# A change to a kernel

A Trainium2 kernel in raw Bass. Each change is traced through the code before it is run; then its result is given, and at the end why.

## The inputs

From the reference program:

~~~python
D_MODEL = 1024
BATCH = 1
SEQ = 512
DEPTH = 2
GRID_W = 64
CTX_LEN = 256
EPS = 1e-6
POOL_WINDOWS = (2, 4, 8, 16)
POOL_GROUPS = len(POOL_WINDOWS)
POOL_GROUP_DIM = D_MODEL // 8
POOL_WIDTH = POOL_GROUPS * POOL_GROUP_DIM
SGU_HEADS = 4
SGU_HEAD_DIM = D_MODEL // 8
SGU_WIDTH = SGU_HEADS * SGU_HEAD_DIM
CHUNK = 128
AB_IN = 2 * POOL_WIDTH + 3 * SGU_WIDTH
AB_MIX = POOL_WIDTH + SGU_WIDTH
FNET_HEADS = 4
FNET_HEAD_DIM = D_MODEL // 8
FNET_WIDTH = FNET_HEADS * FNET_HEAD_DIM
MLA_HEADS = 8
QK_NOPE = 64
QK_ROPE = 32
V_DIM = 64
Q_LORA = D_MODEL // 4
KV_LORA = D_MODEL // 8
MLA_WIDTH = MLA_HEADS * V_DIM
CD_IN = 2 * FNET_WIDTH + Q_LORA + KV_LORA + QK_ROPE + MLA_WIDTH
CD_MIX = FNET_WIDTH + MLA_WIDTH
ROPE_AXIS = QK_ROPE // 2
ROPE_BASE = 10000.0
Q_BLOCK = 128
ALPHA = (2 * DEPTH) ** 0.25
BETA = (8 * DEPTH) ** -0.25
N_EVEN = (DEPTH + 1) // 2
N_ODD = DEPTH // 2
DEPTH_2 = 1
MEM_LEN = 256
NEG_INF = -1e30
CONV_WIDTH = 512
CONV_KERNEL = 31
NSA_HEADS = 8
def setup_inputs(seed=0):
    out = dict(first_inputs(seed))
    for name, value in second_inputs(seed + 1).items():
        if name != "x":
            out[name + "_2"] = value
    return out
def setup_inputs(seed=0):
    import zlib
    import numpy as np
    out = dict(_drawn_inputs(seed))
    spreads = {}
    factors = {'ctx': 8.0,
     'c_ctx': 8.0,
     'ab_b_mod': 8.0,
     'ab_pool_scale': 8.0,
     'ab_sgu_b': 8.0,
     'ab_ln_b': 5.016,
     'cd_b_mod': 8.0,
     'cd_q_norm': 8.0,
     'cd_kv_norm': 8.0,
     'cd_w_q_up': 8.0,
     'cd_w_kv_up': 4.739,
     'cd_ln_b': 4.885,
     'mix_norm_g_2': 6.101,
     'conv_dw_b_2': 3.562,
     'conv_ln_g_2': 6.211,
     'conv_ln_b_2': 7.481,
     'cmp_pos_2': 8.0,
     'cmp_b1_2': 8.0,
     'cmp_b2_2': 8.0,
     'mem_q_norm_g_2': 8.0,
     'mem_kv_norm_g_2': 8.0,
     'peer_norm_g_2': 8.0,
     'peer_w_q_2': 4.14,
     'peer_sub_keys_2': 4.157,
     'peer_u_2': 4.603,
     'peer_v_2': 4.144,
     'final_norm_g_2': 2.823}
    for name, (base, spread) in spreads.items():
        noise = np.random.default_rng([zlib.crc32(name.encode()), seed]).standard_normal(out[name].shape)
        drawn = base * np.exp(spread * noise) if base else spread * noise
        out[name] = __import__('jax').numpy.asarray(drawn.astype(out[name].dtype))
    for name, factor in factors.items():
        out[name] = (out[name] * factor).astype(out[name].dtype)
    return out
~~~

## The kernel

This version passes the check below. Parts that the changes do not touch are left out, as marked.

~~~python
import numpy as np
import concourse.bass as bass
from concourse import mybir
from contextlib import ExitStack
D, L, LC, P = 1024, 512, 256, 128
T = L + LC
KC = D // P
EPS = 1e-6
ALPHA = 4 ** 0.25
NEG = -1e30
SEGS = [(0, L), (L, LC)]
POOL_WINDOWS = (2, 4, 8, 16)
# ... lines 13 to 15 left out
RING = 3
# ... lines 17 to 19 left out
HL = L // 2
# ... lines 21 to 23 left out
BLOCKS = [("ab_mod", 4), ("ab_in", 5), ("ab_gate", 2), ("cd_mod_lo", 3), ("ab_out", 2), ("cd_mod_hi", 3), ("cd_in", 4), ("cd_out", 2), ("mem_k_lo", 1), ("in2", 5),
          ("mem_k_hi", 1), ("mem_v_lo", 1), ("out2", 2), ("mem_v_hi", 1), ("mem_q", 2), ("mem_o", 2), ("peer_q", 4)]
N_BLOCKS = sum(n for _, n in BLOCKS)
# ... lines 27 to 32 stand in the diff
             ("cmp_b1", 2), ("cmp_b2", 1), ("inv_freq", 1), ("cmp_valid", 1), ("iota16", 16)]
N_VEC = sum(n for _, n in VEC_SIZES)
# ... lines 35 to 41 stand in the diff
    for b in range(27, 80):
        if b // 8 % 2 == 1 and done < 8 * KC:
# ... lines 44 to 48 left out
MEM_O_AT = mem_o_steps()
MEM_O_END = [min(b for b, (_, last) in MEM_O_AT.items() if last >= KC * (c + 1)) for c in range(8)]
# ... lines 51 to 57 left out
ROW_BEFORE = [max([k for k in range(i) if ROW_PLACE[k] == ROW_PLACE[i]], default=None) for i in range(N_ROWS)]
ROW_USE = [ROW_PLACE[:i + 1].count(ROW_PLACE[i]) for i in range(N_ROWS)]
class Jobs:
# ... lines 61 to 63 left out
    def take(self, bank):
        self.uses[bank] += 1
        return bank, self.uses[bank]
    def turn(self, n, avoid=()):
        out = []
        for _ in range(n):
            while self.next in avoid:
                self.next = (self.next + 1) % 8
            out.append(self.take(self.next))
            self.next = (self.next + 1) % 8
        return out
    def align(self):
        self.next = 0
def build(nc, a, out):
# ... lines 78 to 84 left out
    with ctx:
        def sem(name):
            return ctx.enter_context(nc.semaphore(name))
# ... lines 88 to 95 left out
        def area(kb, *shape, dt=None):
            n = int(np.prod(shape))
            v = arena[:, int(kb * KB):int(kb * KB) + n]
            if dt is not None:
                v = v.bitcast(dt)
            if len(shape) == 2:
                v = v.rearrange("p (a b) -> p a b", b=shape[1])
            elif len(shape) == 3:
                v = v.rearrange("p (a b c) -> p a b c", b=shape[1], c=shape[2])
            elif len(shape) == 4:
                v = v.rearrange("p (a b c d) -> p a b c d", b=shape[1], c=shape[2], d=shape[3])
            return v
# ... lines 108 to 111 left out
        def vc(name, i=0, n=1):
            return vec[:, vcol[name] + i:vcol[name] + i + n]
        scol = [0]
        def sm(n):
# ... lines 116 to 122 stand in the diff
        A_tok = area(96, 6, 512)
        V_tok = area(108, 6, 512)
# ... lines 125 to 136 left out
        MODR_AB = area(144, 2 * D)
        MODR_GATE = area(191, D)
        MODR_CD = area(96, 3 * D)
# ... lines 140 to 189 left out
        RS2 = area(185, L)
# ... lines 191 to 199 left out
        POSI = area(188, L, dt=i32)
        MEMT = X[:, :, L:T]
# ... lines 202 to 207 stand in the diff
        MPT = area(164, 2, 2, HL)
        RSM = area(192, LC)
# ... lines 210 to 217 stand in the diff
        SUBK = area(152, 16, P)
        PQ = area(168, 4, HL)
        S4 = area(172, 4, 256)
        SQB = area(32, 4, HL)
        SUMA = area(168, HL)
        SUMB = area(36, HL)
        VARB = area(37, HL)
        TMPB = area(38, HL)
        RSB = area(39, HL)
# ... lines 227 to 229 left out
        ROW = [area(kb, 2 * D) for kb in ROW_KB]
        FING = HNT[1]
        JUNK = HNT[0]
        LAST_G = HNT[2]
# ... lines 234 to 278 left out
        last_var = sm(1)
# ... lines 280 to 286 stand in the diff
            lora_sq lora_ready k_rope_ready p_max p_ready pt_used nsa_const_loaded pos_loaded angles cos_sin rooted
            uc_ready conv_pad conv_tap conv_y cmp_exp cmp_ready cmp_pt_used mix_conv
            mem_loaded mem_sq mem_ready subk_loaded fin_loaded idx_ready select_step topk_max topk_exp u_dotted
            gelu_done wgt_ready diag_ready y_full y_free fin_sq fin_sqrt fin_ready
            out_stored pq_full pq_used mem_o_used xb_ready chunks_summed last_sum last_sq last_root last_gain sgu_biased ug_biased row_used p_exp cmp_shifted mask_loaded""".split()
        S = {n: sem(n) for n in names}
        row_full = [sem(f"row_full{i}") for i in range(len(ROW_KB))]
        def bank(j, n=512, lo=0, p0=0, p1=P):
            return psum[p0:p1, j[0] * 512 + lo:j[0] * 512 + lo + n]
        def claim(pe, j):
            if j[1] > 1:
                pe.wait_ge(bank_free[j[0]], j[1] - 1)
        def done(ins, j):
            ins.then_inc(bank_full[j[0]], 1)
        def full(eng, j):
            eng.wait_ge(bank_full[j[0]], j[1])
        def freed(ins, j):
            ins.then_inc(bank_free[j[0]], 1)
        def read_out(eng, jobs):
            last = {}
            for b, n in jobs:
                last[b] = max(n, last.get(b, 0))
            for b, n in last.items():
                eng.wait_ge(bank_free[b], n)
        J = Jobs()
# ... lines 312 to 358 left out
        j_mk = J.turn(1)
# ... lines 360 to 383 left out
        for hh in range(8):
            if hh % 2 == 0:
                j_o2[hh // 2] = J.take(6 + (hh // 2) % 2)
            j_cs[hh] = J.take(5)
            j_cpt[hh] = J.take(5)
            if hh == 5:
                j_ln_cv_var = J.take(5)
            for m in range(8):
                j_s2[8 * hh + m] = J.take((8 * hh + m) % 2)
                j_pt2[8 * hh + m] = J.take(3 + (8 * hh + m) % 2)
        j_mk += [J.take(2) for _ in range(4)]
        j_mv = [J.take(2)]
        j_ln_cv = [[J.take(2)], [j_ln_cv_var]]
        j_mv += [J.take(2)]
        J.align()
# ... lines 399 to 417 stand in the diff
            j_sc.append(J.take(4))
        j_s3.append([J.take(5) for _ in range(4)])
        j_pt3.append([J.take(6) for _ in range(4)])
        j_o3.append([J.take(7) for _ in range(4)])
        j_mo.append([J.take(5 + c % 2) for c in range(8)])
        j_rms_pe.append(J.take(7))
        j_tx.append([J.take(k) for k in (5, 6, 5, 6)])
        j_th.append([J.take(k) for k in (7, 5, 6, 7)])
        first_block, at = {}, 0
        for name, n in BLOCKS:
            first_block[name] = at
# ... lines 429 to 431 left out
        def _(sp):
            sp.dma_start(vec[:, :], a["vec"]).then_inc(S["small_loaded"], 16)
            sp.dma_start(rows[:, :], a["rows"]).then_inc(S["small_loaded"], 16)
            sp.dma_start(ident[:, :], a["ident"]).then_inc(S["small_loaded"], 16)
# ... lines 436 to 453 stand in the diff
            for m in range(6, 8):
                load_queries(m)
            for t in range(3):
                sp.wait_ge(S["fin_ready"], t + 1)
                sp.dma_start(out[t * P:(t + 1) * P, :], HTT[t][:, :]).then_inc(S["out_stored"], 16)
            sp.wait_ge(S["fin_ready"], 5)
            sp.dma_start(out[3 * P:4 * P, :], HTT[3][:, :]).then_inc(S["out_stored"], 16)
            sp.wait_ge(S["out_stored"], 64)
        @block.tensor
        def _(pe):
            mm = nc.tensor.matmul
            def weights(name, i):
                b = first_block[name] + i
                slot = BLOCK_SLOT[b]
                pe.wait_ge(w_full[slot], 16 * BLOCK_SLOT[:b + 1].count(slot))
                return slots[slot]
            def feat(j, w, src, lo, n, m=P, ready=None):
                claim(pe, j)
                kc = KC
                for k in range(kc):
                    if ready is not None:
                        pe.wait_ge(S["h_ready"], ready + k + 1)
                    ins = mm(bank(j, n, p1=m), w[:, k, 0:m], src[:, k, lo:lo + n], start=(k == 0), stop=(k == kc - 1))
                done(ins, j)
# ... lines 478 to 493 left out
            def release_block(job):
                pe.wait_ge(bank_full[job[0]], job[1])
                pe.sem_inc(S["w_used"], 1)
# ... lines 497 to 581 left out
            for s, (lo, n) in enumerate(SEGS):
                if s == 1:
                    pe.wait_ge(S["h_ready"], 16)
# ... lines 585 to 845 left out
            for i in range(64):
# ... lines 847 to 857 left out
                if i == 41:
                    norm_sum(j_ln_cv[1][0], SQ2, 0, L, 4, S["squared"], 32)
# ... lines 860 to 866 left out
            output("out2", j_out2, MIX3, SEGS[:1])
# ... lines 868 to 883 stand in the diff
                                 start=(c == 0), stop=(c == 1))
                done(ins, j)
            def transpose3(s, h):
                j = j_pt3[s][h]
                claim(pe, j)
                pe.wait_ge(S["p_ready"], N1 + 64 + 2 * (4 * s + h + 1))
                for kt in range(2):
                    for qt in range(2):
                        ins = nc.tensor.transpose(bank(j, P, kt * HL + qt * P), MP[:, h % 2, qt, kt * P:(kt + 1) * P], ident[:, :])
                done(ins, j)
            def values3(s, h):
                j = j_o3[s][h]
                claim(pe, j)
                read_out(pe, [j_pt3[s][h]])
                for c in range(2):
                    for kt in range(2):
# ... lines 900 to 915 stand in the diff
                    w = weights("mem_o", c // 4)
# ... lines 917 to 922 stand in the diff
                        if s == 1 and c % 4 == 3:
                            pe.wait_ge(bank_full[j[0]], j[1])
                            pe.sem_inc(S["mem_o_used"], 1)
            mem_o_step(0, 0, 8 * KC)
            chunk_sum(j_rms_pe[0], SUMA[:, :], HL, 40)
            def token_major(job, src, m0, t):
                claim(pe, job)
                for m in range(4):
                    ins = nc.tensor.transpose(bank(job, P, m * P), src[:, m0 + m, t * P:(t + 1) * P], ident[:, :])
                done(ins, job)
            def query_steps(hp, first, last):
                s, m = hp // 8, hp // 2
                pe.wait_ge(S["pq_full"], 16 * (m + 1))
                j = j_pq[hp]
                for n in range(first, last):
                    p, k = divmod(n, KC)
# ... lines 939 to 945 stand in the diff
                    if hp % 2 == 1:
                        pe.wait_ge(bank_full[j[0]], j[1])
                        pe.sem_inc(S["pq_used"], 1)
            def key_scores(hp):
                read_out(pe, [j_pq[hp]])
                j = j_sc[hp]
                claim(pe, j)
                for m in range(4):
                    t, p = divmod(m, 2)
                    ins = mm(bank(j, P, m * P), PQ[:, 2 * (hp % 2) + p, t * P:(t + 1) * P], SUBK[:, 2 * (hp % 8) + p, :],
                             start=True, stop=True)
                done(ins, j)
            def weighted_rows(b):
                for i in BATCHES[b]:
# ... lines 960 to 968 left out
                    for q in range(2):
                        ins = mm(bank(j_y[t][q]), DIAG[i % 4], ROW[ROW_PLACE[i]][:, D + 512 * q:D + 512 * q + 512],
# ... lines 971 to 978 left out
            def second_half(b):
                for h in range(4):
                    if b == ATT_AT[h]:
                        scores3(1, h)
                    if b == ATT_AT[h] + 4:
                        transpose3(1, h)
# ... lines 985 to 992 stand in the diff
                    chunk_sum(j_rms_pe[1], SUMB[:, :], HL, 48)
                if e + 5 <= b < e + 9:
                    t, q = divmod(b - e - 5, 2)
# ... lines 996 to 1012 stand in the diff
                for q, b in enumerate(ITEM_BATCHES[n]):
                    weighted_rows(b)
                    if n % 2 == 0 and n // 2 + 2 < HEADS2:
                        query_steps(n // 2 + 2, 2 * q, 2 * q + 2)
                    if n % 2 == 1 and q == 2 and n // 2 + 2 < HEADS2:
                        key_scores(n // 2 + 2)
                    second_half(b)
        @block.scalar
        def _(act):
            fn = nc.scalar.activation
            def copy_out(j, dst, n=512, func=ACT.Copy, p0=0, p1=P, free=True, lo=0):
                full(act, j)
                ins = fn(dst, bank(j, n, lo, p0, p1), func)
                if free:
                    freed(ins, j)
# ... lines 1028 to 1032 left out
            fn(cond[:, :, :].rearrange("p k s -> p (k s)"), vc("cond", 0, 16), ACT.Silu).then_inc(S["cond_ready"], 1)
            for b in range(4):
                modulation_rows_out(j_mod_ab_rows[b], b, MODR_AB)
            act.wait_ge(S["inputs_loaded"], 16)
# ... lines 1037 to 1043 left out
            for k in range(KC):
                fn(X[:, k, :], X[:, k, :], ACT.Copy, scale=ALPHA).then_inc(S["x_scaled"], 1)
# ... lines 1046 to 1053 left out
            fn(sgu_rstd[:, :], mv[:, :, 1], ACT.Sqrt, bias=eps_col[:, :]).then_inc(S["sgu_sqrt"], 1)
# ... lines 1055 to 1059 left out
            def squares(dst, src, lo, n, kc, ready=None, r0=0):
                for k in range(kc):
                    if ready is not None:
                        act.wait_ge(ready, r0 + k + 1)
                    fn(dst[:, k, lo:lo + n], src[:, k, lo:lo + n], ACT.Square).then_inc(S["squared"], 1)
            def root(j, dst, n):
                read_out(act, [j])
                fn(dst, NEWTON[:, 0:n], ACT.Abs_reciprocal_sqrt).then_inc(S["rooted"], 1)
# ... lines 1068 to 1077 left out
            def modulated(s, lo, n):
                for k in range(KC):
                    act.wait_ge(S["scaled"], KC * s + k + 1)
                    fn(H[:, k, lo:lo + n], X[:, k, lo:lo + n], ACT.Identity, bias=fold_b[:, k, s:s + 1],
                       scale=fold_g[:, k, s:s + 1]).then_inc(S["h_ready"], 1)
# ... lines 1083 to 1091 left out
            for c in range(2):
                fn(CQSQ[c][:, :], CQ[:, c, :], ACT.Square).then_inc(S["lora_sq"], 1)
            fn(LSQ[:, :], CKV[:, :], ACT.Square).then_inc(S["lora_sq"], 1)
            act.wait_ge(S["mem_loaded"], 16)
            for k in range(KC):
                fn(MEMSQ[:, k, :], MEMT[:, k, :], ACT.Square).then_inc(S["mem_sq"], 1)
# ... lines 1098 to 1139 left out
            fn(SIN[:, :], ANG[:, :], ACT.Sin).then_inc(S["cos_sin"], 1)
            act.wait_ge(S["angles"], 2)
            fn(COS[:, :], ANK[:, :], ACT.Sin).then_inc(S["cos_sin"], 1)
# ... lines 1143 to 1145 left out
            for k in range(KC):
                act.wait_ge(S["scaled"], 16 + k + 1)
                fn(SQ[:, k, 0:L], X[:, k, 0:L], ACT.Square, bias=vc("cd_ln_b", k), scale=vc("cd_ln_g", k))\
                    .then_inc(S["squared"], 1)
# ... lines 1150 to 1178 left out
            def cmp_exp(hh):
                act.wait_ge(S["cmp_shifted"], hh + 1)
                fn(PC[:, :, 0:N_CMP], PC[:, :, 0:N_CMP], ACT.Exp, scale=0.125).then_inc(S["cmp_exp"], 1)
# ... lines 1182 to 1199 left out
            for i in range(65):
# ... lines 1201 to 1208 left out
                if i in (12, 16, 20, 24):
                    copy_out(j_mk[i // 4 + 1], MK[:, i // 4 + 1, :], LC)
                if i == 37:
                    squares(SQ2, CACC, 0, L, 4, S["centered"], 24)
                if i == 43:
                    root(j_ln_cv[1][0], RS2[:, :], L)
                if i in (32, 50):
                    copy_out(j_mv[i // 50], MV[:, i // 50, 0:512])
                if i == 49:
                    for c in range(4):
                        act.wait_ge(S["scaled"], 24 + c + 1)
                        fn(CACC[:, c, :], CACC[:, c, :], ACT.Silu, bias=vc("conv_ln_b", c), scale=vc("conv_ln_g", c))\
                            .then_inc(S["mix_conv"], 1)
# ... lines 1222 to 1233 stand in the diff
                act.wait_ge(S["p_max"], N1 + 64 + 4 * s + h + 1)
                for qt in range(2):
                    ins = fn(MP[:, h % 2, qt, :], bank(j, LC, LC * qt), ACT.Exp, bias=nmx[:, c + qt:c + qt + 1], scale=0.0625,
                             accum_out=rsum[:, c + qt:c + qt + 1])
                freed(ins, j)
            def transposed3(s, h):
                copy_out(j_pt3[s][h], MPT[:, h % 2, :, :].rearrange("p a b -> p (a b)"))
            def values_out(s, h):
# ... lines 1242 to 1258 stand in the diff
                if hp >= 2:
                    act.wait_ge(S["select_step"], (2 * (hp - 2) + 1) * SELECT_STEPS + 1)
                copy_out(j_sc[hp], S4[:, 2 * (hp % 2):2 * (hp % 2) + 2, :].rearrange("p a b -> p (a b)"))
            def topk_exp(n):
                act.wait_ge(S["topk_max"], n + 1)
                fn(gexp[:, :], best[:, :], ACT.Exp, bias=nbest[:, :], accum_out=gsum[:, :]).then_inc(S["topk_exp"], 1)
            def activate(b):
# ... lines 1266 to 1268 left out
                fn(x, x, ACT.Gelu_apprx_tanh).then_inc(S["gelu_done"], 1)
            def diagonals(b):
                act.wait_ge(S["wgt_ready"], b + 1)
                for i in BATCHES[b]:
# ... lines 1273 to 1275 left out
                    fn(DIAG[i % 4], ident[:, :], ACT.Copy, scale=GATES[:, n, e:e + 1]).then_inc(S["diag_ready"], 1)
            def square(t):
                act.wait_ge(S["y_free"], t + 1)
                fn(JUNK[:, :], HTT[t][:, :], ACT.Square, accum_out=fsq[:, t:t + 1]).then_inc(S["fin_sq"], 1)
# ... lines 1280 to 1283 left out
            def second_half(b):
                for h in range(4):
                    if b == ATT_AT[h] + 2:
                        exp3(1, h)
                    if b == ATT_AT[h] + 6:
                        transposed3(1, h)
                    if b == ATT_AT[h] + 9:
                        values_out(1, h)
                for c in range(8):
                    if b == MEM_O_END[c] + 3:
# ... lines 1294 to 1296 left out
                        fn(SQB[:, c % 4, :], XB[:, c, :], ACT.Square).then_inc(S["squared"], 1)
                e = MEM_O_END[7]
                if b == e + 7:
                    read_out(act, [j_rms_pe[1]])
                    fn(RSB[:, :], VARB[:, :], ACT.Abs_reciprocal_sqrt).then_inc(S["rooted"], 1)
                if e + 8 <= b < e + 12:
                    t, q = divmod(b - e - 8, 2)
                    copy_out(j_tx[1][b - e - 8], HTT[2 + t][:, 512 * q:512 * q + 512])
# ... lines 1305 to 1322 stand in the diff
                        for t in range(2):
# ... lines 1324 to 1326 left out
                    if n + 2 < ITEMS and q == 5:
                        topk_exp(n + 2)
                    diagonals(b)
                    if n % 2 == 1 and n // 2 + 2 < HEADS2:
                        if q == 1:
                            query_out(n // 2 + 2)
                        if q == 4:
                            scores_out(n // 2 + 2)
# ... lines 1335 to 1338 left out
            fn(spare_col[:, :], eps_col[:, :], ACT.Abs_reciprocal_sqrt)
            for q in range(2):
                act.wait_ge(S["last_sum"], q + 1)
                fn(JUNK[:, 512 * q:512 * q + 512], HTT[3][:, 512 * q:512 * q + 512], ACT.Square, accum_out=last_sq[:, q:q + 1])\
                    .then_inc(S["last_sq"], 1)
                act.wait_ge(S["last_sq"], q + 1)
                if q == 0:
                    fn(last_var[:, :], last_sq[:, 0:1], ACT.Identity, bias=eps_col[:, :], scale=1.0 / D).then_inc(S["last_root"], 1)
# ... lines 1347 to 1351 left out
            fn(HTT[3][:, 512:D], LAST_G[:, 512:D], ACT.Copy, scale=frt[:, 3:4]).then_inc(S["fin_ready"], 1)
        @block.vector
        def _(dve):
# ... lines 1355 to 1382 left out
            dve.wait_ge(S["inputs_loaded"], 16)
# ... lines 1384 to 1440 left out
            def add_chunk(dst, src, first):
                if summed[0]:
                    dve.wait_ge(S["chunks_summed"], summed[0])
                if first:
                    ins = v.tensor_copy(dst, src)
                else:
                    ins = v.tensor_tensor(dst, dst, src, ALU.add)
                ins.then_inc(S["chunks_summed"], 1)
                summed[0] += 1
# ... lines 1450 to 1458 left out
            counts = {"centered": 0, "rooted": 0, "rstd": 0, "scaled": 0, "h": 0}
            def center(j, buf, lo, n, kc, size):
# ... lines 1461 to 1466 left out
                dve.wait_ge(S["centered"], counts["centered"])
# ... lines 1468 to 1472 left out
            def inverse(rs, n):
                counts["rooted"] += 1
                dve.wait_ge(S["rooted"], counts["rooted"])
                newton(rs, NEWTON[:, 0:n], NEWTON[:, 512:512 + n]).then_inc(S["rstd_ready"], 1)
                counts["rstd"] += 1
                dve.wait_ge(S["rstd_ready"], counts["rstd"])
            def invert(j, rs, size, n=L):
                variance(j, size, n)
                inverse(rs, n)
# ... lines 1482 to 1485 left out
            def rms_apply(rs, gain, src, dst, n, kc=KC):
                for k in range(kc):
                    v.scalar_tensor_tensor(out=dst[:, k, 0:n], in0=src[:, k, 0:n], scalar=vc(gain, k), in1=rs,
                                           op0=ALU.mult, op1=ALU.mult).then_inc(S["h_ready"], 1)
                counts["h"] += kc
# ... lines 1491 to 1509 left out
            for k in range(KC):
                dve.wait_ge(S["h_ready"], k + 1)
# ... lines 1512 to 1603 left out
            for k in range(KC):
                dve.wait_ge(S["squared"], 24 + k + 1)
# ... lines 1606 to 1684 left out
            for i in range(64):
# ... lines 1686 to 1698 left out
                if i % 16 == 3 and i > 3:
                    j = j_o2[i // 16 - 1]
                    full(dve, j)
                    freed(v.tensor_copy(OATT[:, i // 16 - 1, :], bank(j)), j)
# ... lines 1703 to 1707 left out
                if i == 44:
                    inverse(RS2[:, :], L)
                if i == 46:
                    scale(RS2[:, :], CACC, 0, L, 4)
            j = j_o2[3]
            full(dve, j)
            freed(v.tensor_copy(OATT[:, 3, :], bank(j)), j)
            for c in range(8):
                j = j_out2[c]
                full(dve, j)
# ... lines 1718 to 1725 stand in the diff
                full(dve, j)
                link(v.reduce_max(mx[:, c:c + 2], bank(j).rearrange("p (a b) -> p a b", a=2), axis=AX))
                v.tensor_scalar(nmx[:, c:c + 2], mx[:, c:c + 2], -0.0625, None, ALU.mult).then_inc(S["p_max"], 1)
            def normalise3(s, h):
                c = 2 * (h % 4)
                read_out(dve, [j_s3[s][h]])
                link(v.reciprocal(rinv[:, c:c + 2], rsum[:, c:c + 2]))
# ... lines 1733 to 1752 stand in the diff
                        row_max3(1, h)
                    if b == ATT_AT[h] + 3:
                        normalise3(1, h)
                for c in range(8):
                    j = j_mo[1][c]
                    if b == MEM_O_END[c] + 2:
# ... lines 1759 to 1761 left out
                        freed(v.tensor_tensor(XB[:, c, :], bank(j, HL), XB[:, c, :], ALU.add), j)
                    if b == MEM_O_END[c] + 4:
                        dve.wait_ge(S["squared"], 52 + c + 1)
                        add_chunk(SUMB[:, :], SQB[:, c % 4, :], c == 0)
                e = MEM_O_END[7]
                j = j_rms_pe[1]
                if b == e + 6:
                    full(dve, j)
                    freed(v.tensor_scalar(VARB[:, :], bank(j, HL), 1.0 / D, EPS, ALU.mult, ALU.add), j)
                if b == e + 8:
                    counts["rooted"] += 1
                    dve.wait_ge(S["rooted"], counts["rooted"])
                    newton(RSB[:, :], VARB[:, :], TMPB[:, :]).then_inc(S["rstd_ready"], 1)
                    counts["rstd"] += 1
                    dve.wait_ge(S["rstd_ready"], counts["rstd"])
                if e + 9 <= b < e + 11:
                    for k in range(4 * (b - e - 9), 4 * (b - e - 8)):
                        v.scalar_tensor_tensor(out=HB[:, k, :], in0=XB[:, k, :], scalar=vc("peer_g", k), in1=RSB[:, :],
                                               op0=ALU.mult, op1=ALU.mult).then_inc(S["h_ready"], 1)
# ... lines 1781 to 1794 left out
                return x.rearrange("p (o j) -> p o j", o=1).to_broadcast([P, 16, 16])
# ... lines 1796 to 1802 stand in the diff
                    chained(v.tensor_copy(tidf[:, :], tidx[:, :]), n)
# ... lines 1804 to 1811 left out
            def experts(n):
                for p, pf in enumerate((paf, pbf)):
                    chained(v.tensor_tensor(EQ[:, :, :], along_j(pf[:, :]), along_k(vc("iota16", 0, 16)), ALU.is_equal), n)
# ... lines 1815 to 1819 left out
                dve.wait_ge(S["topk_exp"], n + 1)
# ... lines 1821 to 1879 left out
            for q in range(2):
                half = slice(512 * q, 512 * q + 512)
                full(dve, j_y[3][q])
                v.tensor_tensor(HTT[3][:, half], HTT[3][:, half], bank(j_y[3][q]), ALU.add).then_inc(S["last_sum"], 1)
            for q in range(2):
                half = slice(512 * q, 512 * q + 512)
                dve.wait_ge(S["last_sum"], q + 1)
                v.tensor_tensor(LAST_G[:, half], HTT[3][:, half], FING[:, half], ALU.mult).then_inc(S["last_gain"], 1)
# ... lines 1888 to 1893 left out
            v.tensor_scalar(HTT[3][:, 0:512], LAST_G[:, 0:512], frt[:, 3:4], None, ALU.mult).then_inc(S["fin_ready"], 1)
        @block.gpsimd
        def _(pool):
            g = nc.gpsimd
            def load(dst, name, ready):
                pool.dma_start(dst, a[name]).then_inc(S[ready], 16)
# ... lines 1900 to 1923 left out
            load(flat3(DFTL[:, :, :, :]), "dft_l", "fft_const_loaded")
            load(flat2(FNETW[:, :, :]), "fnet_w", "fft_const_loaded")
            pool.wait_ge(S["h_ready"], 16)
# ... lines 1927 to 1932 left out
            load(POSI[:, :], "positions", "pos_loaded")
            for dst, name in ((flat3(CMPW1[:, :, :, :]), "cmp_w1"), (flat2(CMASK[:, :, :]), "cmp_mask"),
                              (RMAT[:, :], "nsa_swap"), (flat2(CMPW2[:, :, :]), "cmp_w2"), (flat2(CPOS[:, :, :]), "cmp_pos")):
                load(dst, name, "nsa_const_loaded")
# ... lines 1937 to 1939 left out
            read_out(pool, j_ca + j_cb)
            for c in range(4):
# ... lines 1942 to 1948 stand in the diff
                g.tensor_copy(XB[:, c, :], X[:, c, HL:L]).then_inc(S["xb_ready"], 1)
            pool.wait_ge(S["xb_ready"], KC)
            read_out(pool, j_tx[0])
            for i in range(N_ROWS):
# ... lines 1953 to 1957 left out
                else:
# ... lines 1959 to 1968 stand in the diff
                g.indirect_dma_start(out=ROW[ROW_PLACE[i]][:, :], out_offset=None, in_=a["peer_uv"],
                                     in_offset=bass.IndirectOffsetOnAxis(ap=IDX[:, n, e:e + 1], axis=0))\
# ... lines 1971 to 2016 left out
def kernel(**inputs):
# ... lines 2018 to 2025 left out
    out2 = i["w_out_2"][0]
# ... lines 2027 to 2093 left out
~~~

## The check

Each version is built for the chip and then run in the instruction-level simulator with its race detector on. The run must end, and the outputs must be finite and agree with the reference within bounds. A version can fail by a data race, a semaphore race, a deadlock, NaN or inf, wrong values, a read of memory that it has not written, or a refusal by the build. The simulator fills memory that was never written with NaN and refuses most reads of bytes that still belong to an earlier tile.

## Change 1, to the kernel above

~~~diff
--- before.py
+++ after.py
@@ -27,6 +27,10 @@
 FIRST_OF_TWO = sum(n for _, n in BLOCKS[:[name for name, _ in BLOCKS].index("cd_out")])
 BLOCK_SLOT = [b if b < 4 else (b - 1) % RING if b < FIRST_OF_TWO else (b - FIRST_OF_TWO + 1) % 2 for b in range(N_BLOCKS)]
 N_RING = N_BLOCKS - 4
+QUERY_SLOT = BLOCK_SLOT[N_RING - 4]
+FREE_SLOT = BLOCK_SLOT[N_RING - 3]
+BLOCK_SLOT[N_RING - 2] = 4
+BLOCK_SLOT[N_RING - 1] = QUERY_SLOT
 VEC_SIZES = [("cond", 16), ("ab_b_mod", 24), ("cd_b_mod", 24), ("pool_scale", 4), ("ab_ln_g", 8), ("ab_ln_b", 8),
              ("cd_ln_g", 8), ("cd_ln_b", 8), ("q_norm", 2), ("kv_norm", 1), ("mix_g", 8), ("memq_g", 8),
              ("memkv_g", 8), ("peer_g", 8), ("conv_w", 4 * TAPS), ("conv_b", 4), ("conv_ln_g", 4), ("conv_ln_b", 4),
@@ -35,7 +39,7 @@
 ITEM_TILE = [2 * (n // 16) + n % 2 for n in range(ITEMS)]
 TILE_FIRST = [min(n for n in range(ITEMS) if ITEM_TILE[n] == t) for t in range(4)]
 TILE_LAST = [max(n for n in range(ITEMS) if ITEM_TILE[n] == t) for t in range(4)]
-ROW_KB = [48, 56, 64, 72, 80, 176, 184, 40, 160, 16, 24, 32, 96, 112]
+ROW_KB = [48, 56, 64, 72, 80, 16 * FREE_SLOT, 16 * FREE_SLOT + 8, 40, 160, 176, 184, 32, 96, 112]
 ATT_AT = [8, 11, 14, 17]
 def mem_o_steps():
     out, done = {}, 0
@@ -116,7 +120,7 @@
             scol[0] += n
             assert scol[0] <= 976
             return small[:, scol[0] - n:scol[0]]
-        slots = [area(kb, 4, KC, P) for kb in (0, 16, 32, 96)]
+        slots = [area(kb, 4, KC, P) for kb in (0, 16, 32, 96, 176)]
         X = area(48, KC, T)
         H = area(72, KC, T)
         SQ = H
@@ -202,6 +206,10 @@
         MEMSQ = area(108, KC, LC)
         MK = area(32, KC, LC)
         MV = area(40, 2, D)
+        HM = area(72, 2, KC, HL)
+        SQA = area(72, KC, HL)
+        RSM2 = area(120, L)
+        RSA = area(169, HL)
         MQ = area(96, 2, KC, HL)
         MO = MQ
         MP = area(160, 2, 2, LC)
@@ -210,8 +218,8 @@
         HA = area(96, KC, HL)
         HB = area(104, KC, HL)
         XB = area(112, KC, HL)
-        HTT_A, HTT_B = area(120, 2, D), area(0, 2, D)
-        HNT_A, HNT_B = area(144, 2, D), area(8, 2, D)
+        HTT_A, HTT_B = area(120, 2, D), area(16 * QUERY_SLOT, 2, D)
+        HNT_A, HNT_B = area(144, 2, D), area(16 * QUERY_SLOT + 8, 2, D)
         HTT = [HTT_A[:, 0, :], HTT_A[:, 1, :], HTT_B[:, 0, :], HTT_B[:, 1, :]]
         HNT = [HNT_A[:, 0, :], HNT_A[:, 1, :], HNT_B[:, 0, :], HNT_B[:, 1, :]]
         PQW = area(128, 4, KC, P)
@@ -280,7 +288,7 @@
         last_rstd = sm(1)
         bank_full = [sem(f"bank_full{b}") for b in range(8)]
         bank_free = [sem(f"bank_free{b}") for b in range(8)]
-        w_full = [sem(f"w_full{s}") for s in range(RING + 1)]
+        w_full = [sem(f"w_full{s}") for s in range(RING + 2)]
         names = """w_used small_loaded inputs_loaded const_ready dve_step cond_ready mod_ab_ready mod_cd_ready
             h1_dve h1_act x_scaled sgu_stats sgu_var sgu_sqrt vn_ready ug_ready ab_const_loaded residual
             centered squared rstd_ready scaled norm_ready h_ready fft_const_loaded mla_const_loaded
@@ -399,19 +407,21 @@
         j_rms_mq = J.turn(1)
         j_out2 = J.turn(8, [j_rms_mq[0][0]])
         j_mv += J.turn(2)
-        j_mq = J.turn(8)
+        j_mq = [[J.take(6 + c % 2) for c in range(8)]]
+        j_mq.append([J.take(6 + c % 2) for c in range(4)])
         j_s3 = [[J.take(h % 2) for h in range(4)]]
         j_pt3 = [[J.take(2 + h % 2) for h in range(4)]]
-        j_o3 = [[J.take(4 + h) for h in range(4)]]
+        j_o3 = [[J.take(4 + h % 2) for h in range(4)]]
         J.align()
         j_rms_pe = J.turn(1)
         j_mo = [J.turn(8, [j_rms_pe[0][0]])]
-        j_tx = [[J.take(k) for k in (0, 1, 2, 3)]]
-        j_pq = [J.take(4)]
-        j_th = [[J.take(k) for k in (5, 6, 7, 0)]]
-        j_sc = [J.take(1)]
-        j_pq.append(J.take(4))
-        j_sc.append(J.take(2))
+        j_pq0 = [J.take(4), J.take(6)]
+        j_sc0 = [J.take(1), J.take(2)]
+        j_tx = [[J.take(k) for k in (0, 3, 5, 7)]]
+        j_th = [[J.take(k) for k in (4, 6, 0, 3)]]
+        j_mq[1] += [J.take(k) for k in (5, 7, 5, 7)]
+        j_pq = [None, J.take(4)]
+        j_sc = [None, J.take(2)]
         j_y = [[J.take(2 * (t % 2)), J.take(2 * (t % 2) + 1)] for t in range(4)]
         for hp in range(2, HEADS2):
             j_pq.append(J.take(4))
@@ -436,18 +446,20 @@
             def load(b, slot):
                 sp.dma_start(slots[slot].rearrange("p a k m -> p (a k m)"), a["weights"][b, :, :])\
                   .then_inc(w_full[slot], 16)
-            for b in range(N_RING):
-                if b == 4:
-                    sp.dma_start(X[:, :, :].rearrange("p a b -> p (a b)"), a["xin"]).then_inc(S["inputs_loaded"], 16)
-                if b >= 4:
-                    sp.wait_ge(S["w_used"], max(c for c in range(b) if BLOCK_SLOT[c] == BLOCK_SLOT[b]) + 1)
-                load(b, BLOCK_SLOT[b])
             def load_queries(m):
                 if m:
                     sp.wait_ge(S["pq_used"], m)
                 sp.dma_start(PQW[:, :, :, :].rearrange("p a k m -> p (a k m)"), a["weights"][N_RING + m % 4, :, :])\
                   .then_inc(S["pq_full"], 16)
-            for m in range(6):
+            for b in range(N_RING):
+                if b == 4:
+                    sp.dma_start(X[:, :, :].rearrange("p a b -> p (a b)"), a["xin"]).then_inc(S["inputs_loaded"], 16)
+                if b == N_RING - 1:
+                    load_queries(0)
+                if b >= 4:
+                    sp.wait_ge(S["w_used"], max([c for c in range(b) if BLOCK_SLOT[c] == BLOCK_SLOT[b]], default=first_block["out2"] + 1) + 1)
+                load(b, BLOCK_SLOT[b])
+            for m in range(1, 6):
                 load_queries(m)
             sp.wait_ge(S["y_free"], 2)
             sp.dma_start(FING[:, :], a["final_g"]).then_inc(S["fin_loaded"], 16)
@@ -868,16 +880,22 @@
             chunk_sum(j_rms_mq[0], SUM2[:, :], L, 32)
             for t in range(2):
                 memory_values(1, t, 0, KC)
-            pe.wait_ge(S["h_ready"], 32)
-            for b in range(2):
-                w = weights("mem_q", b)
-                for c in range(4):
-                    feat(j_mq[4 * b + c], w[:, c, :, :], H, 0, L)
-                release_block(j_mq[4 * b + 3])
-            read_out(pe, j_mk + j_mv + j_mq)
+            read_out(pe, j_mk + j_mv)
+            def memory_queries(s, c):
+                w = weights("mem_q", c // 4)
+                j = j_mq[s][c]
+                claim(pe, j)
+                for k in range(KC):
+                    if c == 0:
+                        pe.wait_ge(S["h_ready"], 32 + 8 * s + k + 1)
+                    ins = mm(bank(j, HL), w[:, c % 4, k, :], HM[:, s, k, :], start=(k == 0), stop=(k == KC - 1))
+                done(ins, j)
+                if s == 1 and c % 4 == 3:
+                    release_block(j)
             def scores3(s, h):
                 j = j_s3[s][h]
                 claim(pe, j)
+                read_out(pe, j_mq[s][2 * h:2 * h + 2])
                 for qt in range(2):
                     for c in range(2):
                         ins = mm(bank(j, LC, LC * qt), MQ[:, s, 2 * h + c, qt * P:(qt + 1) * P], MK[:, 2 * h + c, :],
@@ -900,16 +918,27 @@
                         ins = mm(bank(j, HL, HL * c), MV[:, kt, h * 256 + c * P:h * 256 + (c + 1) * P], MPT[:, h % 2, kt, :],
                                  start=(kt == 0), stop=(kt == 1))
                 done(ins, j)
+            for c in range(5):
+                memory_queries(0, c)
             scores3(0, 0)
+            memory_queries(0, 5)
             scores3(0, 1)
-            for h in range(4):
-                transpose3(0, h)
-                if h + 2 < 4:
-                    scores3(0, h + 2)
-                if h:
-                    values3(0, h - 1)
+            memory_queries(0, 6)
+            transpose3(0, 0)
+            memory_queries(0, 7)
+            transpose3(0, 1)
+            values3(0, 0)
+            memory_queries(1, 0)
+            scores3(0, 2)
+            memory_queries(1, 1)
+            scores3(0, 3)
+            transpose3(0, 2)
+            values3(0, 1)
+            memory_queries(1, 2)
+            transpose3(0, 3)
+            values3(0, 2)
+            memory_queries(1, 3)
             values3(0, 3)
-            read_out(pe, j_o3[0])
             def mem_o_step(s, first, last):
                 for n in range(first, last):
                     c, k = divmod(n, KC)
@@ -917,6 +946,8 @@
                     j = j_mo[s][c]
                     if k == 0:
                         claim(pe, j)
+                    if c == 0 and k % 2 == 0:
+                        read_out(pe, [j_o3[s][k // 2]])
                     ins = mm(bank(j, HL), w[:, c % 4, k, :], MO[:, s, k, :], start=(k == 0), stop=(k == KC - 1))
                     if k == KC - 1:
                         done(ins, j)
@@ -939,7 +970,7 @@
                     if n == 0:
                         claim(pe, j)
                     if hp % 8 == 0 and p == 0:
-                        pe.wait_ge(S["h_ready"], 32 + 8 * s + k + 1)
+                        pe.wait_ge(S["h_ready"], 48 + 8 * s + k + 1)
                     ins = mm(bank(j, HL, HL * p), PQW[:, 2 * (hp % 2) + p, k, :], (HA, HB)[s][:, k, :], start=(k == 0), stop=(k == KC - 1))
                 if last == 2 * KC:
                     done(ins, j)
@@ -985,8 +1016,6 @@
                     if b == ATT_AT[h] + 7:
                         values3(1, h)
                 if b in MEM_O_AT:
-                    if b == min(MEM_O_AT):
-                        read_out(pe, j_o3[1])
                     mem_o_step(1, *MEM_O_AT[b])
                 e = MEM_O_END[7]
                 if b == e + 4:
@@ -996,17 +1025,41 @@
                     token_major(j_tx[1][b - e - 5], XB, 4 * q, t)
                 if 92 <= b < 96:
                     t, q = divmod(b - 92, 2)
-                    pe.wait_ge(S["h_ready"], 48)
+                    pe.wait_ge(S["h_ready"], 64)
                     token_major(j_th[1][b - 92], HB, 4 * q, t)
-            for t in range(2):
-                for q in range(2):
-                    token_major(j_tx[0][2 * t + q], X, 4 * q, t)
-            query_steps(0, 0, 2 * KC)
-            for t in range(2):
-                for q in range(2):
-                    token_major(j_th[0][2 * t + q], HA, 4 * q, t)
+            def first_queries(t, p):
+                if (t, p) == (0, 0):
+                    pe.wait_ge(S["pq_full"], 16)
+                j = j_pq0[t]
+                if p == 0:
+                    claim(pe, j)
+                for k in range(KC):
+                    if (t, p) == (0, 0):
+                        pe.wait_ge(S["h_ready"], 48 + k + 1)
+                    ins = mm(bank(j, P, P * p), PQW[:, p, k, :], HA[:, k, t * P:(t + 1) * P], start=(k == 0), stop=(k == KC - 1))
+                if p == 1:
+                    done(ins, j)
+            def first_scores(t):
+                read_out(pe, [j_pq0[t]])
+                j = j_sc0[t]
+                claim(pe, j)
+                for p in range(2):
+                    ins = mm(bank(j, P, p * P), PQ[:, p, t * P:(t + 1) * P], SUBK[:, p, :], start=True, stop=True)
+                done(ins, j)
+            first_queries(0, 0)
+            first_queries(0, 1)
+            first_queries(1, 0)
             pe.wait_ge(S["subk_loaded"], 16)
-            key_scores(0)
+            first_scores(0)
+            first_queries(1, 1)
+            token_major(j_tx[0][0], X, 0, 0)
+            first_scores(1)
+            for m in range(1, 4):
+                token_major(j_tx[0][m], X, 4 * (m % 2), m // 2)
+            for m in range(4):
+                token_major(j_th[0][m], HA, 4 * (m % 2), m // 2)
+            for c in range(4, 8):
+                memory_queries(1, c)
             query_steps(1, 0, 2 * KC)
             key_scores(1)
             for n in range(ITEMS):
@@ -1222,12 +1275,11 @@
             for k in range(KC):
                 read_out(act, [j_out2[k]])
                 fn(SQ[:, k, 0:L], X[:, k, 0:L], ACT.Square).then_inc(S["squared"], 1)
-            root(j_rms_mq[0], RS2[:, :], L)
+            root(j_rms_mq[0], RSM2[:, :], L)
             for t in range(2):
                 copy_out(j_mv[2 + t], MV[:, t, 512:D])
-            for c in range(8):
-                full(act, j_mq[c])
-                freed(fn(MQ[:, :, c, :], bank(j_mq[c]).rearrange("p (a b) -> p a b", a=2), ACT.Copy), j_mq[c])
+            def memory_queries_out(s, c):
+                copy_out(j_mq[s][c], MQ[:, s, c, :], HL)
             def exp3(s, h):
                 j = j_s3[s][h]
                 c = 2 * (h % 4)
@@ -1242,17 +1294,31 @@
                 j = j_o3[s][h]
                 full(act, j)
                 freed(fn(MO[:, s, 2 * h:2 * h + 2, :], bank(j).rearrange("p (a b) -> p a b", a=2), ACT.Copy), j)
-            for h in range(6):
-                if h < 4:
-                    exp3(0, h)
-                if 1 <= h <= 4:
-                    transposed3(0, h - 1)
-                if h >= 2:
-                    values_out(0, h - 2)
+            for c in range(5):
+                memory_queries_out(0, c)
+            exp3(0, 0)
+            memory_queries_out(0, 5)
+            exp3(0, 1)
+            memory_queries_out(0, 6)
+            transposed3(0, 0)
+            memory_queries_out(0, 7)
+            transposed3(0, 1)
+            values_out(0, 0)
+            memory_queries_out(1, 0)
+            exp3(0, 2)
+            memory_queries_out(1, 1)
+            exp3(0, 3)
+            transposed3(0, 2)
+            values_out(0, 1)
+            memory_queries_out(1, 2)
+            transposed3(0, 3)
+            values_out(0, 2)
+            memory_queries_out(1, 3)
+            values_out(0, 3)
             for k in range(KC):
                 read_out(act, [j_mo[0][k]])
-                fn(SQ[:, k, 0:HL], X[:, k, 0:HL], ACT.Square).then_inc(S["squared"], 1)
-            root(j_rms_pe[0], RS2[:, 0:HL], HL)
+                fn(SQA[:, k, :], X[:, k, 0:HL], ACT.Square).then_inc(S["squared"], 1)
+            root(j_rms_pe[0], RSA[:, :], HL)
             def query_out(hp):
                 copy_out(j_pq[hp], PQ[:, 2 * (hp % 2):2 * (hp % 2) + 2, :].rearrange("p a b -> p (a b)"))
             def scores_out(hp):
@@ -1305,18 +1371,25 @@
                 if 94 <= b < 98:
                     t, q = divmod(b - 94, 2)
                     copy_out(j_th[1][b - 94], HNT[2 + t][:, 512 * q:512 * q + 512])
-            for t in range(2):
-                for q in range(2):
-                    copy_out(j_tx[0][2 * t + q], HTT[t][:, 512 * q:512 * q + 512])
-            query_out(0)
-            for t in range(2):
-                for q in range(2):
-                    copy_out(j_th[0][2 * t + q], HNT[t][:, 512 * q:512 * q + 512])
-            scores_out(0)
+            def first_query_out(t):
+                full(act, j_pq0[t])
+                freed(fn(PQ[:, 0:2, t * P:(t + 1) * P], bank(j_pq0[t], 2 * P).rearrange("p (a b) -> p a b", a=2), ACT.Copy), j_pq0[t])
+            first_query_out(0)
+            copy_out(j_sc0[0], S4[:, 0, :], 256)
+            first_query_out(1)
+            copy_out(j_tx[0][0], HTT[0][:, 0:512])
+            copy_out(j_sc0[1], S4[:, 1, :], 256)
+            for m in range(1, 4):
+                copy_out(j_tx[0][m], HTT[m // 2][:, 512 * (m % 2):512 * (m % 2) + 512])
+            for m in range(4):
+                copy_out(j_th[0][m], HNT[m // 2][:, 512 * (m % 2):512 * (m % 2) + 512])
+            topk_exp(0)
+            for c in range(4, 7):
+                memory_queries_out(1, c)
+            topk_exp(1)
+            memory_queries_out(1, 7)
             query_out(1)
-            topk_exp(0)
             scores_out(1)
-            topk_exp(1)
             for n in range(ITEMS):
                 for q, b in enumerate(ITEM_BATCHES[n]):
                     if (n, q) == (20, 0):
@@ -1718,8 +1791,12 @@
                 freed(v.tensor_tensor(X[:, c, 0:L], bank(j), X[:, c, 0:L], ALU.add), j)
                 dve.wait_ge(S["squared"], 36 + c + 1)
                 add_chunk(SUM2[:, :], SQ[:, c, 0:L], c == 0)
-            invert(j_rms_mq[0], RS2[:, :], D)
-            rms_apply(RS2[:, :], "memq_g", X, H, L)
+            invert(j_rms_mq[0], RSM2[:, :], D)
+            for s in range(2):
+                for k in range(KC):
+                    v.scalar_tensor_tensor(out=HM[:, s, k, :], in0=X[:, k, HL * s:HL * s + HL], scalar=vc("memq_g", k),
+                                           in1=RSM2[:, HL * s:HL * s + HL], op0=ALU.mult, op1=ALU.mult).then_inc(S["h_ready"], 1)
+            counts["h"] += 2 * KC
             def row_max3(s, h):
                 j = j_s3[s][h]
                 c = 2 * (h % 4)
@@ -1733,20 +1810,17 @@
                 for qt in range(2):
                     v.tensor_scalar(MP[:, h % 2, qt, :], MP[:, h % 2, qt, :], rinv[:, c + qt:c + qt + 1], None, ALU.mult)\
                         .then_inc(S["p_ready"], 1)
-            row_max3(0, 0)
-            row_max3(0, 1)
             for h in range(4):
+                row_max3(0, h)
                 normalise3(0, h)
-                if h + 2 < 4:
-                    row_max3(0, h + 2)
             for c in range(8):
                 j = j_mo[0][c]
                 full(dve, j)
                 freed(v.tensor_tensor(X[:, c, 0:HL], bank(j, HL), X[:, c, 0:HL], ALU.add), j)
                 dve.wait_ge(S["squared"], 44 + c + 1)
-                add_chunk(SUMA[:, :], SQ[:, c, 0:HL], c == 0)
-            invert(j_rms_pe[0], RS2[:, 0:HL], D, HL)
-            rms_apply(RS2[:, 0:HL], "peer_g", X, HA, HL)
+                add_chunk(SUMA[:, :], SQA[:, c, :], c == 0)
+            invert(j_rms_pe[0], RSA[:, :], D, HL)
+            rms_apply(RSA[:, :], "peer_g", X, HA, HL)
             def second_half(b):
                 for h in range(4):
                     if b == ATT_AT[h] + 2:
@@ -1796,7 +1870,7 @@
             def best_keys(n, p):
                 if p == 0:
                     chain[0] = 0
-                    read_out(dve, [j_sc[n // 2]])
+                    read_out(dve, [j_sc[n // 2] if n >= 2 else j_sc0[n]])
                     chained(v.tensor_copy(W2[:, :, :].rearrange("p a b -> p (a b)"), S4[:, n % 4, :]), n)
                 top16(W2[:, p, :], W2R[:, p, :], tval[:, p * 16:(p + 1) * 16], tidx[:, p * 16:(p + 1) * 16], n)
                 if p == 1:
@@ -1942,7 +2016,7 @@
                 g.tensor_tensor(UC[:, c, TAPS - 1:], CA[:, c, :], SB2[:, c, :], ALU.mult).then_inc(S["uc_ready"], 1)
             pool.wait_ge(S["uc_ready"], 4)
             load(MASK[:, :], "mask", "mask_loaded")
-            full(pool, j_mq[7])
+            full(pool, j_mq[0][3])
             load(flat2(SUBK[:, :, :]), "sub_keys", "subk_loaded")
             read_out(pool, j_out2)
             for c in range(KC):
@@ -1959,10 +2033,12 @@
                     kb = ROW_KB[ROW_PLACE[i]]
                     if kb in (40, 160):
                         full(pool, j_o3[1][3])
-                    elif kb in (16, 24):
+                    elif kb == 80 or kb < 32:
+                        pool.wait_ge(S["w_used"], N_RING - 2)
+                    elif kb in (176, 184):
                         pool.wait_ge(S["mem_o_used"], 2)
                     elif kb in (32, 112):
-                        pool.wait_ge(S["h_ready"], 48)
+                        pool.wait_ge(S["h_ready"], 64)
                         read_out(pool, j_tx[1])
                     elif kb == 96:
                         full(pool, j_sc[7])
~~~

### Trace

1. The diff, hunk by hunk.
 - `BLOCK_SLOT`: the last two ring blocks move to slot 4 and `QUERY_SLOT`.
 - `ROW_KB`: 176/184 swap positions with 16/24, now written through `FREE_SLOT`.
 - `slots` gains area 176.
 - New views: `HM` (72), `SQA` (72), `RSM2` (120), `RSA` (169). `HTT_B`/`HNT_B` follow `QUERY_SLOT`.
 - `w_full` gains one semaphore.
 - Bank jobs: `j_mq` becomes two lists of eight half-width jobs; `j_pq0` and `j_sc0` are new; `j_o3`, `j_tx` and `j_th` change banks.
 - SP: `load_queries(0)` goes before block N_RING-1, and slot 4 gets a default wait.
 - PE: `memory_queries(s, c)` replaces the `feat` calls, interleaved with attention; `read_out` waits move; the `h_ready` thresholds change; `first_queries` and `first_scores` are new.
 - ACT: evacuations are reordered to match, and squares go to `SQA`.
 - DVE: memory-query normalisation writes `HM` in two halves; the row-max order changes.
 - Pool: the SUBK wait and the row waits change.

2. Slots. The `BLOCKS` prefix sums give cd_out 23, out2 33-34, mem_v_hi 35, mem_q 36-37, mem_o 38-39, peer_q 40-43, so N_RING = 40. From block 23 on the slot is (b-22)%2, so 36→0 and 37→1. `QUERY_SLOT` = 0 and `FREE_SLOT` = 1; 38→4 and 39→0. `w_full` has RING+2 = 5 entries, indices 0 to 4, which covers slot 4. `FREE_SLOT` rows sit at 16 and 24, as `kb < 32` expects.

3. Does the slot 4 load overwrite something live? It covers 176 to 192 KB; `RS2` at 185 is inside. SP issues block 37 first, which waits for `w_used` 36 (last slot 1 user is 35), so block 38 effectively follows 36 even though its own default is 34+1 = 35. `release_block` waits on `bank_full`, so out2 is complete by then. That needs `mix_conv`, which follows `scale(RS2...)`. The two later users of `RS2` moved to `RSM2` and `RSA`. Where `NEWTON` lies is left out, so no finding rests on it. For the printed names this closes.

4. Slot 0 reuse: block 39 waits for 36+1 = 37, given by `memory_queries(1, 3)` through `if s == 1 and c % 4 == 3`. Both halves have read mem_q block 0 by then. `memory_queries(1, 7)` gives 38, which equals N_RING-2 in Pool's wait for rows 16, 24 and 80. `HM` has 2*8*256 fp32 = 16 KB, 72 to 88, so row 80 does need its second half finished. The counts agree.

5. The `h_ready` arithmetic. `HM` is written in two loops of eight with `.then_inc(S["h_ready"], 1)`, 16 increments where `rms_apply` gave 8. What was the count before this point? In the passing version PE issued `pe.wait_ge(S["h_ready"], 32)` before reading the whole of `H` for mem_q, after eight increments by `rms_apply(RS2[:, :], "memq_g", X, H, L)`. Its first peer queries waited for `32 + 8 * s + k + 1`: 33..40 for `HA`, 41..48 for `HB`, and the transposes of `HB` waited for 48.

6. Test of an alternative base of 32. Then the old wait for 32 would be met before any `H` write, and the old waits 33..40 would be met by mem_q increments, leaving `HA` reads unordered with DVE. That version passes the race detector, so the base must be 24: mem_q brought it to 32, `HA` to 40, `HB` to 48. Earlier printed waits for 16 fit two `modulated` passes of eight; the mixer's normalisation gives the next eight, 24.

7. With the change, DVE counts from 24: `HM` s=0 gives 25..32, `HM` s=1 gives 33..40, `HA` 41..48, `HB` 49..56. PE's new wait is `32 + 8 * s + k + 1` at c == 0. For s=0, k=0 waits for 33 and k=7 for 40: met, merely late, since DVE writes both halves without needing PE. Matmuls (0, 0) to (0, 7) proceed.

8. For s=1, `memory_queries(1, 0)` with k=0 waits for 41. The only increments past 40 come from `rms_apply(RSA[:, :], "peer_g", X, HA, HL)`. Could DVE reach that while PE is parked? DVE must first run `normalise3(0, h)` for h = 0..3 and `full(dve, j)` on `j_mo[0][c]`. `row_max3(0, 2)` needs `scores3(0, 2)`, which stands after `memory_queries(1, 0)` on PE, and `mem_o_step(0, 0, 8 * KC)` stands later still. The cycle is closed: PE waits for `HA`, DVE waits for bank jobs that PE has not issued. ACT parks in `memory_queries_out(1, 0)` on the same job's `bank_full`.

9. Can another engine lift `h_ready`? ACT increments it only in `modulated`, printed with KC per segment and already inside the 24. Pool and PE only wait on it. The later thresholds follow the same offset: `48 + 8 * s + k + 1` asks 49..56 for `HA`, whose own increments are 41..48, and the two waits for 64 exceed the total of 56. They are behind the stop.

10. Remaining places. `first_query_out` has legal ACT reads of PSUM into `PQ`. `topk_exp(0)` precedes `memory_queries_out(1, 4)` on ACT but needs only `j_sc0[0]`, which PE has issued, so no cycle lies there. `j_tx` and `j_th` claims on banks 0, 3, 4, 5, 6 and 7 pair with ACT copies in the same order. The Trainium skill's debugging page names an unsatisfiable set of semaphore waits as a usual cause of kernel hangs, and step 8 has that form.

11. Weighing: the wait for 41 in `memory_queries(1, 0)` is unsatisfiable on every schedule, given the base of 24 that the passing waits imply. No race found stands ahead of it. Should the hidden base differ, the rest appears consistent, which leaves a small doubt. The forecast is that PE stops there for ever and the run ends in a deadlock.

Verdict before the run: it deadlocks (chance of passing: 10 in 100).

### Result

The version deadlocked.

~~~text
DeadlockException: Deadlock detected!
simulate(): machine quiescent with 60 timeline(s) still parked — deadlock:
  core 0 I-12144: parked on SemWait { wait: SyncWait { sync_type: semaphore, id: 100, ant_name: Some("bank_full0"), wait_mode: sem_ge_imm, wait_value: Some(75), wait_reg: None }, receive_overhead_ns: 7 }
  core 0 I-132: parked on SemWait { wait: SyncWait { sync_type: semaphore, id: 121, ant_name: Some("w_used"), wait_mode: sem_ge_imm, wait_value: Some(37), wait_reg: None }, receive_overhead_ns: 0 }
  core 0 I-15980: parked on SemWait { wait: SyncWait { sync_type: semaphore, id: 108, ant_name: Some("bank_free0"), wait_mode: sem_ge_imm, wait_value: Some(77), wait_reg: None }, receive_overhead_ns: 8 }
[cut]
~~~

## Trying a fix

Step 8 found it: `w_used` 37 is the release owed by `memory_queries(1, 3)`, behind PE's wait for 41. `bank_full0` 75 and `bank_free0` 77 likely belong to DVE and Pool; the rest is cut. Step 9's later thresholds need the same eight removed.

~~~diff
--- before.py
+++ after.py
@@ -888,5 +888,5 @@
                 for k in range(KC):
                     if c == 0:
-                        pe.wait_ge(S["h_ready"], 32 + 8 * s + k + 1)
+                        pe.wait_ge(S["h_ready"], 24 + 8 * s + k + 1)
                     ins = mm(bank(j, HL), w[:, c % 4, k, :], HM[:, s, k, :], start=(k == 0), stop=(k == KC - 1))
                 done(ins, j)
@@ -971,5 +971,5 @@
                         claim(pe, j)
                     if hp % 8 == 0 and p == 0:
-                        pe.wait_ge(S["h_ready"], 48 + 8 * s + k + 1)
+                        pe.wait_ge(S["h_ready"], 40 + 8 * s + k + 1)
                     ins = mm(bank(j, HL, HL * p), PQW[:, 2 * (hp % 2) + p, k, :], (HA, HB)[s][:, k, :], start=(k == 0), stop=(k == KC - 1))
                 if last == 2 * KC:
@@ -1026,5 +1026,5 @@
                 if 92 <= b < 96:
                     t, q = divmod(b - 92, 2)
-                    pe.wait_ge(S["h_ready"], 64)
+                    pe.wait_ge(S["h_ready"], 56)
                     token_major(j_th[1][b - 92], HB, 4 * q, t)
             def first_queries(t, p):
@@ -1036,5 +1036,5 @@
                 for k in range(KC):
                     if (t, p) == (0, 0):
-                        pe.wait_ge(S["h_ready"], 48 + k + 1)
+                        pe.wait_ge(S["h_ready"], 40 + k + 1)
                     ins = mm(bank(j, P, P * p), PQW[:, p, k, :], HA[:, k, t * P:(t + 1) * P], start=(k == 0), stop=(k == KC - 1))
                 if p == 1:
@@ -2039,5 +2039,5 @@
                         pool.wait_ge(S["mem_o_used"], 2)
                     elif kb in (32, 112):
-                        pool.wait_ge(S["h_ready"], 64)
+                        pool.wait_ge(S["h_ready"], 56)
                         read_out(pool, j_tx[1])
                     elif kb == 96:
~~~

From a base of 24, `HM` now meets waits 25 to 40, `HA` 41 to 48 and `HB` 49 to 56, each after its own write, so the cycle opens. PE may start the first half while DVE writes the second, in disjoint parts of `HM`. The risk is a fault hidden behind the stop: left-out users of 128 KB or 176 KB under the earlier loads, or a left-out `h_ready` wait. The printed order of banks and areas looks consistent, so passing is likelier. Chance of passing: 80 in 100.

The patched version passed the check.

The pass confirms the base of 24 and the five thresholds as a set; no run tested one threshold alone, and the patched version was not run on a chip. The patch cures the fault: each wait again names its own producer's increments, with no order added and no part of the change given up. That `bank_full0` belongs to DVE and `bank_free0` to Pool stays a likelihood. The printed code shows no further threshold to mend.

## Why change 1 failed

The rule comes from the code: a wait on a shared counting semaphore may not exceed the increments that can precede it. Before the change the thresholds 32, 33..40 and 41..48 matched their producers, because mem_q added only eight. Moving only the first threshold would leave PE to stop at 49 in `first_queries`, since `HA` ends at 48 (not run). A chip would hang too: the Trainium skill's page on debugging hangs lists an unsatisfiable set of semaphore waits as a cause.

The trace in hindsight. The forecast was right. Steps 6 to 8 decided it, and the result fits the stop at `memory_queries(1, 0)`, though no printed line of the message shows the wait for 41. Step 8 is false in "The only increments past 40 come from `rms_apply(RSA...": `HB` also adds 49..56, as step 7 itself says, though `HA` is the first. Step 9 is false in "asks 49..56 for `HA`": `query_steps(0, ...)` is gone, so `48 + 8 * s + k + 1` runs only at hp = 8, s = 1, and asks 57..64 for `HB`; `HA` is waited for by `48 + k + 1`. Step 6 rested partly on left-out lines for the mixer's eight increments. The pass of the patched version settles the doubt over a different hidden base.

To carry over. When a change alters how many increments a shared counting semaphore gets, recount the total before it, from the old waits where the producers are left out, and check each later threshold against its own producer's range, in the order the engine issues them.
